# A change to a kernel

A Trainium2 kernel in raw Bass. Each change is traced through the code before it is run; then its result is given, and at the end why.

## The inputs

From the reference program:

~~~python
D_MODEL = 1024
BATCH = 1
SEQ = 256
DEPTH = 2
CHUNK = 64
Q_BLOCK = 128
PLE_DIM = 256
MLA_HEADS = 4
MLA_NOPE = 64
MLA_ROPE = 32
MLA_V = 64
MLA_Q_RANK = 192
MLA_KV_RANK = 128
ROPE_THETA = 10000.0
DIFF_HEADS = 4
DIFF_QK = 64
DIFF_V = 2 * DIFF_QK
SB_HEADS = 4
SB_D = 64
REL_BUCKETS = 32
REL_MAX_DIST = 128
N_EXPERTS = 16
N_GROUPS = 4
EXPERTS_PER_GROUP = N_EXPERTS // N_GROUPS
TOP_K = 2
D_EXPERT = 512
MLA_IN = MLA_Q_RANK + MLA_KV_RANK + MLA_ROPE
DIFF_IN = 2 * DIFF_HEADS * 2 * DIFF_QK + DIFF_HEADS * DIFF_V
SB_IN = 3 * SB_HEADS * SB_D
D_IN = MLA_IN + DIFF_IN + SB_IN
D_MIX = MLA_HEADS * MLA_V + DIFF_HEADS * DIFF_V + SB_HEADS * SB_D
DEEPNORM_ALPHA = (2 * DEPTH) ** 0.25
DEEPNORM_BETA = (8 * DEPTH) ** -0.25
EPS = 1e-5
NEG_INF = -1e30
N_META = 16
GRID_W = 64
BLOCK = 128
FRONT_PAD = BLOCK - N_META
EPS_2 = 1e-6
D_FF = 4 * D_MODEL
A_HEADS = 4
A_DK = 128
A_DV = 128
A_CHUNK = 64
A_CONV = 5
A_QKW = A_HEADS * A_DK
A_VW = A_HEADS * A_DV
B_HEADS = 8
B_KV = 2
def setup_inputs(seed=0):
    out = dict(first_inputs(seed))
    for name, value in second_inputs(seed + 1).items():
        if name != "x":
            out[name + "_2"] = value
    return out
def setup_inputs(seed=0):
    import zlib
    import numpy as np
    out = dict(_drawn_inputs(seed))
    spreads = {}
    factors = {'mla_q_norm': 8.0,
     'mla_kv_norm': 4.355,
     'attn_norm_g_2': 3.746,
     'a_out_norm_g_2': 6.909,
     'b_q_norm_g_2': 8.0,
     'b_k_norm_g_2': 8.0,
     'b_sink_2': 8.0,
     'c_q_norm_g_2': 8.0,
     'c_k_norm_g_2': 8.0}
    for name, (base, spread) in spreads.items():
        noise = np.random.default_rng([zlib.crc32(name.encode()), seed]).standard_normal(out[name].shape)
        drawn = base * np.exp(spread * noise) if base else spread * noise
        out[name] = __import__('jax').numpy.asarray(drawn.astype(out[name].dtype))
    for name, factor in factors.items():
        out[name] = (out[name] * factor).astype(out[name].dtype)
    return out
~~~

## The kernel

This version passes the check below. Parts that the changes do not touch are left out, as marked.

~~~python
import concourse.bass as bass
from concourse import mybir
from contextlib import ExitStack
import numpy as np
import math
F32 = mybir.dt.float32
F32R = mybir.dt.float32r
I32 = mybir.dt.int32
ALU = mybir.AluOpType
ACT = mybir.ActivationFunctionType
AX = mybir.AxisListType
P = 128
DM = 1024
KC = DM // P
S = 256
NT = S // P
# ... lines 17 to 20 left out
EPS = 1e-5
ALPHA = float((2 * DEPTH) ** 0.25)
MLA_H, MLA_NOPE, MLA_ROPE, MLA_V, MLA_QR, MLA_KVR = 4, 64, 32, 64, 192, 128
# ... lines 24 to 26 left out
DIFF_H, DIFF_QK, DIFF_V = 4, 64, 128
# ... lines 28 to 50 left out
N_META, GRID_W, LEVELS = 16, 64, 7
NT2 = NT + 1
LT = S + N_META
EPS2 = 1e-6
D_FF = 4 * DM
A_H, A_D, A_CONV = 4, 128, 5
A_W = A_H * A_D
NA = 3 * A_H
B_H, B_KV, B_HD, B_WIN = 8, 2, 64, 128
B_QW, B_KVW = B_H * B_HD, B_KV * B_HD
C_H, C_KV, C_HD = 8, 2, 128
C_QW, C_KVW = C_H * C_HD, C_KV * C_HD
GRP = 4
CONV_IN = LT + A_CONV - 1
BA = 4 * A_H
KVB = BA + 2 * B_KVW
TOKP = NT2 * P
def rows(t):
    return P if t < NT else N_META
# ... lines 70 to 97 left out
        half, blk = r >> lev & 1, r >> (lev + 1)
# ... lines 99 to 101 left out
    cut = n
# ... lines 103 to 122 left out
SLOT_W = 4096
def program(nc, A, out):
    ctx = ExitStack()
    with ctx:
        def sb(name, n, dt=F32):
            return ctx.enter_context(nc.sbuf_tensor(name, [P, n], dt))
        def sem(name):
            return ctx.enter_context(nc.semaphore(name))
        def sb_pair(name, n):
            at = (nc.sbuf_base + 31) // 32 * 32
            return sb(name, n), nc.alloc_sbuf_tensor_at(name + "_r", [P, n], F32R, offset=at)
        ps = ctx.enter_context(nc.psum_tensor("ps", [P, 8, 512], F32))
        ring, ring_r = sb_pair("ring", NSLOT * SLOT_W)
        consts = sb("consts", CONST1)
        h_t = sb("h", 3 * DM)
        hT_t, hT_r = sb_pair("hT", KC * 272)
        y_t, y_r = sb_pair("y", NT * DM)
# ... lines 140 to 149 stand in the diff
        def C(name):
# ... lines 151 to 159 left out
        bias = bias_t[:, :].rearrange("p (h w) -> p h w", h=DIFF_H)
# ... lines 161 to 163 left out
        def view(a, n, of=arena, **kw):
            v = of[:, a:a + n]
            if kw:
                pat = kw.pop("pat")
                v = v.rearrange(pat, **kw)
            return v
# ... lines 170 to 213 left out
        def tiny(n):
            a = free[0]
            free[0] += n
            return small[:, a:a + n]
        posq_i, rope_n = tiny(NT), tiny(2 * NT * HALF)
        posq = tiny(NT)
        ang = tiny(2 * NT * HALF)
# ... lines 221 to 230 stand in the diff
        posk_i = view(10816, S)
        posk = view(10816 + S, S)
        rel = view(10816 + 2 * S, 384)
# ... lines 234 to 241 left out
        g_sub = prm[:, MLA_QR + MLA_KVR:MLA_QR + MLA_KVR + DIFF_V]
# ... lines 243 to 252 left out
        qkvF = view(3312, NA * TOKP, pat="p (c s) -> p c s", c=NA)
        tz = view(7920, NT2 * A_W, pat="p (t n) -> p t n", t=NT2)
        tqb = view(9456, NT2 * B_QW, pat="p (t n) -> p t n", t=NT2)
        tkvb = view(10992, NT2 * KVB, pat="p (t n) -> p t n", t=NT2)
        cacc = view(11808, 8 * LT, pat="p (c s) -> p c s", c=8)
# ... lines 258 to 264 stand in the diff
            v = ring[:, WORK2 + a:WORK2 + a + n]
            if kw:
                v = v.rearrange(kw.pop("pat"), **kw)
            return v
        def heads(v):
            return v.rearrange("p (h d) -> p h d", h=4)
# ... lines 271 to 274 left out
        X_ = [heads(work(7168 + d * 2048, 512)) for d in range(2)]
        BT = [heads(work(7680 + d * 2048, 512)) for d in range(2)]
        state = [heads(work(10240 + d * 512, 512)) for d in range(2)]
        resid = [heads(work(11264 + d * 512, 512)) for d in range(2)]
# ... lines 279 to 284 stand in the diff
        w_pT = work(3584, 3 * 512, pat="p (b h q) -> p b h q", b=3, h=4)
        cq = view(0, NT * C_QW, pat="p (t n) -> p t n", t=NT)
        ckv = view(2048, NT2 * 2 * C_KVW, pat="p (t n) -> p t n", t=NT2)
        cqr = view(3584, NT * C_QW, pat="p (t n) -> p t n", t=NT)
        ckr = view(5632, NT2 * C_KVW, pat="p (t n) -> p t n", t=NT2)
# ... lines 290 to 319 left out
        ss2, rstd2, tA, tB = tiny2(32), tiny2(32), tiny2(32), tiny2(32)
        beta_t, g_t, sp_t, neg_a = tiny2(24), tiny2(24), tiny2(24), tiny2(8)
        gcl, egc, edec, egl = tiny2(48), tiny2(24), tiny2(24), tiny2(24)
        mx2, nm2, sm2, rs2, sk2 = tiny2(24), tiny2(24), tiny2(24), tiny2(24), tiny2(24)
        gqs = tiny2(P)
        eps2 = tiny2(1)
        beta3 = beta_t.rearrange("p (t c) -> p t c", t=NT2)
        g3 = g_t.rearrange("p (t c) -> p t c", t=NT2)
        sp3 = sp_t.rearrange("p (t c) -> p t c", t=NT2)
# ... lines 329 to 334 left out
        p_alog, p_dt, p_ag, p_bq, p_bk, p_sink, p_cq, p_ck = (row_par(n) for n in (8, 8, A_D, B_HD, B_HD, 8, C_HD, C_HD))
# ... lines 336 to 339 left out
        ab_mm, ab_ev = sem("ab_mm"), sem("ab_ev")
        conv_done, conv_act, sq_ready = sem("conv_done"), sem("conv_act"), sem("sq_ready")
        l2_mm, l2_root, l2_done = sem("l2_mm"), sem("l2_root"), sem("l2_done")
        tok_mm, tok_ev = sem("tok_mm"), sem("tok_ev")
        qn_ready, qT2_mm, qT2_ev = sem("qn_ready"), sem("qT2_mm"), sem("qT2_ev")
        s2_mm, s2_ready, s2_exp = sem("s2_mm"), sem("s2_ready"), sem("s2_exp")
        pT2_mm, pT2_ev, o2_mm, o2_ev = sem("pT2_mm"), sem("pT2_ev"), sem("o2_mm"), sem("o2_ev")
        decay_dve, decay_act, gc_mm = (sem(n) for n in ("decay_dve", "decay_act", "gc_mm"))
# ... lines 348 to 357 left out
        c_mm, c_ev = sem("c_mm"), sem("c_ev")
# ... lines 359 to 398 left out
        out_done = sem("out_done")
# ... lines 400 to 409 stand in the diff
        SCAN = [(s, d, ((2, 0, 1), (1, 0, 2))[d][s]) for s in range(3) for d in range(2)]
        def last_level(t, lev):
            return lev == (3 if t == 2 else LEVELS - 1)
        ATT = [[(t, g) for t in range(NT2) for g in range(B_KV)], [(t, g) for t in range(NT) for g in range(C_KV)]]
# ... lines 414 to 458 left out
        def _(sp):
# ... lines 460 to 537 left out
            for L in range(DEPTH):
# ... lines 539 to 548 left out
                else:
                    sp.wait_ge(f2_mm, 8 * 8)
                    ff_load(L, 0, 1, 0)
# ... lines 552 to 558 stand in the diff
                with sp.Fori(1, FF_TURNS) as i:
# ... lines 560 to 564 left out
                if L == 0:
                    sp.wait_ge(f1_mm, 4 * 7)
                    sp.dma_start(slot(0, KC), cols_of("w_qkv_c", C_QW, 2 * C_KVW)).then_inc(slot_full[0], 16)
# ... lines 568 to 572 left out
        def _(pool):
# ... lines 574 to 576 left out
        def _(pe):
            def mm(o, lhsT, rhs, a, z):
                return pe.matmul(o, lhsT, rhs, start=a, stop=z)
# ... lines 580 to 836 left out
            def attend(which, q, k, v, probs, pTs, kvw, tile_rows):
                steps, base = ATT[which], ATT_BASE[which]
                def score(i):
                    t, g = steps[i]
                    if i > 0:
                        pe.wait_ge(s2_ready, base + i)
                    for hd in range(GRP):
                        ins = mm(ps[0:tile_rows(t), hd, 0:LT], q(t, g, hd), k(g), True, True)
                    ins.then_inc(s2_mm, 1)
                score(0)
                for i, (t, g) in enumerate(steps):
                    r = tile_rows(t)
                    if i + 1 < len(steps):
                        score(i + 1)
                    pe.wait_ge(s2_exp, base + i + 1)
                    for b in range(NT2):
                        for hd in range(GRP):
                            ins = pe.transpose(ps[0:rows(b), 4 + b, hd * P:hd * P + r], probs[i % 2][0:r, hd, cols(b)], ident[0:r, 0:r])
                    ins.then_inc(pT2_mm, 1)
                    pe.wait_ge(pT2_ev, base + i + 1)
                    if i > 0:
                        pe.wait_ge(o2_ev, base + i)
                    for hd in range(GRP):
                        for b in range(NT2):
                            ins = mm(ps[0:r, 7, hd * kvw:(hd + 1) * kvw], pTs[0:rows(b), b, hd, 0:r], v(b, g), b == 0, b == NT2 - 1)
                    ins.then_inc(o2_mm, 1)
            normed_T(0, 0)
            for i, (s, j, t, n) in enumerate(AB_GROUPS):
                if i == 0 or AB_GROUPS[i - 1][0] != s:
                    pe.wait_ge(slot_full[s], ab_full[s])
                if i >= 4:
                    pe.wait_ge(ab_ev, i - 3)
                b = 4 + i % 4
                w = ring[:, s * SLOT_W:s * SLOT_W + KC * (KVB if s == 5 else 512)].rearrange("p (k n) -> p k n", k=KC)
                for k in range(KC):
                    if j is None:
                        ins = mm(ps[0:rows(t), b, 0:n], uT[:, k, cols(t)], w[:, k, 0:n], k == 0, k == KC - 1)
# ... lines 874 to 881 stand in the diff
                ins = pe.transpose(ps[:, 3, cols(t)], tkvb[0:rows(t), t, BA:BA + B_KVW], ident[0:rows(t), 0:rows(t)])
                ins.then_inc(qT2_mm, 1)
# ... lines 884 to 896 stand in the diff
            for t in range(NT2):
                for part in range(2):
# ... lines 899 to 901 left out
                    for hd in range(A_H):
# ... lines 903 to 908 stand in the diff
            mm(ps[:, 0, 24:48], ones[:, :], g_t, True, True).then_inc(gc_mm, 1)
            pe.wait_ge(decay_dve, 3)
# ... lines 911 to 1063 left out
        def _(act):
            chain = [0]
            def link(ins):
                ins.then_inc(act_chain, 1)
                chain[0] += 1
                act.wait_ge(act_chain, chain[0])
# ... lines 1070 to 1227 left out
            act.dma_start(bias_t[:, 0:CONST.shape[1] - CONST2], A["consts"][:, CONST2:]).then_inc(const2_load, 16)
# ... lines 1229 to 1231 left out
            act.dma_start(h[0:N_META, NT, :], A["meta"]).then_inc(const2_load, 16)
            def squares(n):
                for t in range(NT2):
                    link(act.activation(sq_junk, h[:, t, :], ACT.Square, scale=DM ** -0.5, accum_out=ss2[:, t:t + 1]))
                act.activation(tA[:, 0:1], ss2[:, 0:1], ACT.Copy).then_inc(sq_done, 1)
            def to_yT(n, tiles):
                for t in range(tiles):
                    for half in range(2 if t < NT else 1):
# ... lines 1240 to 1242 left out
                            ins = copy(uT[:, 4 * half:4 * half + 4, cols(t)], ps[:, 2 * t + half, :].rearrange("p (c s) -> p c s", c=4))
# ... lines 1244 to 1250 stand in the diff
                    r = tile_rows(t)
                    act.wait_ge(s2_ready, base + i + 1)
                    if which == 0:
                        act.activation(sk2[0:r, 4 * i:4 * i + 4], sk2[0:r, 4 * i:4 * i + 4], ACT.Exp)
                    for hd in range(GRP):
                        c = 4 * i + hd
                        ins = act.activation(probs[i % 2][0:r, hd, :], probs[i % 2][0:r, hd, :], ACT.Exp,
                                             bias=nm2[0:r, c:c + 1], accum_out=sm2[0:r, c:c + 1])
                    ins.then_inc(s2_exp, 1)
                exps(0)
                for i, (t, g) in enumerate(steps):
                    r = tile_rows(t)
                    if i + 1 < len(steps):
                        exps(i + 1)
                    act.wait_ge(pT2_mm, base + i + 1)
# ... lines 1266 to 1271 stand in the diff
                if i == 0:
# ... lines 1273 to 1275 left out
                if j is not None:
                    e = A_CONV // 2
                    copy(xc[:, 4 * s + j, e:e + N_META], ps[:, b, S:LT])
                    ins = copy(xc[:, 4 * s + j, e + N_META:e + LT], ps[:, b, 0:S])
                else:
# ... lines 1281 to 1312 stand in the diff
            act.activation(edec, edec, ACT.Exp).then_inc(decay_act, 1)
            step = 0
            for ti, t in enumerate((2, 0, 1)):
                for d in range(2):
                    act.wait_ge(dec_arg, 2 * ti + d + 1)
                    act.activation(T_[d], T_[d], ACT.Exp).then_inc(dec_exp, 1)
                for d in range(2):
                    act.wait_ge(t_mm, 2 * ti + d + 1)
                    copy(T_[d], heads(ps[:, 6 + d, :])).then_inc(t_ev, 1)
                for lev in range(1, 4 if t == 2 else LEVELS):
                    for d in range(2):
                        act.wait_ge(x_mm, step + 1)
                        copy(X_[d], heads(ps[:, 2 + d, :])).then_inc(x_ev, 1)
                        step += 1
            act.activation(tz, tz, ACT.Silu).then_inc(z_silu, 1)
# ... lines 1328 to 1362 left out
            for i, (s, t, c0) in enumerate(C_GROUPS):
                act.wait_ge(c_mm, i + 1)
                dst = cq[:, t, c0:c0 + 512] if s else ckv[0:rows(t), t, :]
# ... lines 1366 to 1371 left out
            for g in range(C_KV):
                copy(cKT[:, g, :], ps[:, 4 + g, 0:LT]).then_inc(qT2_ev, 1)
# ... lines 1374 to 1377 left out
        def _(dve):
            chain = [0]
            def link(ins):
                ins.then_inc(dve_chain, 1)
                chain[0] += 1
                dve.wait_ge(dve_chain, chain[0])
            def tt(o, a, b, op):
                return dve.tensor_tensor(o, a, b, op)
            def ts(o, a, s1, s2, op0, op1=ALU.bypass):
                return dve.tensor_scalar(o, a, s1, s2, op0, op1)
# ... lines 1388 to 1400 stand in the diff
            dve.tensor_copy(posq, posq_i.bitcast(I32)).then_inc(dve_chain, 1)
            chain[0] += 1
            link(dve.tensor_copy(posk, posk_i.bitcast(I32)))
# ... lines 1404 to 1415 left out
            ts(ang, ang, -PI_IN, PI_IN, ALU.max, ALU.min).then_inc(ang_ready, 1)
# ... lines 1417 to 1425 left out
            with dve.Fori(0, NEDGE // 2) as e:
                for d in range(2):
                    a, _ = CAT["t5_edge"]
# ... lines 1429 to 1435 left out
            for l in range(DEPTH):
# ... lines 1437 to 1442 left out
                dve.tensor_copy(rope_m[:, 64:66], lam).then_inc(lam_ready, 1)
                dve.wait_ge(u_ev, NU * l + 2)
                lat_q, lat_k = u1[:, :, 0:MLA_QR], u1[:, :, MLA_QR:MLA_QR + MLA_KVR]
# ... lines 1446 to 1453 stand in the diff
                    if t == 0:
# ... lines 1455 to 1503 left out
                for t in range(NT):
# ... lines 1505 to 1513 left out
                    ts(nm[:, 8 * t:8 * t + 8], mx[:, 8 * t:8 * t + 8], -1.0, None, ALU.mult).then_inc(s_ready, 1)
# ... lines 1515 to 1523 left out
                for t in range(NT):
                    dve.wait_ge(o_mm, 4 * l + 3 + t)
                    o = y[:, t, 256:768].rearrange("p (h d) -> p h d", h=DIFF_H)
# ... lines 1527 to 1537 stand in the diff
                dve.wait_ge(z_log, l + 1)
                stt(zt, zm, 0.0, zt, ALU.max, ALU.add).then_inc(z_sp, 1)
                dve.wait_ge(z_sum, l + 1)
                tt(zm, zm, ps[:, 4:8, 0:384], ALU.subtract).then_inc(z_arg, 1)
                def layer_norm(n, add):
                    dve.wait_ge(ln_load, 32 * (n + 1))
                    for t in range(NT):
                        for half in range(2):
                            c = slice(half * 512, half * 512 + 512)
# ... lines 1547 to 1556 stand in the diff
                    dve.wait_ge(ln_done, 2 * (n + 1))
                    dve.tensor_copy(rope_m[:, 0:1], h[:, 0, 0:1]).then_inc(ln_used, 1)
# ... lines 1559 to 1692 left out
            def normed(n, g_, split=False):
# ... lines 1694 to 1698 left out
                for t in range(NT2):
                    for half in range(2 if t < NT else 1):
# ... lines 1701 to 1704 left out
                        shape = [P, 4, P] if t < NT else [P, KC, N_META]
                        tt(uT[:, k, cols(t)], src, g_[:, k].unsqueeze(2).to_broadcast(shape), ALU.mult).then_inc(uT_full if split else uT_ev, 1)
                if split:
                    for i, (k, c) in enumerate(UT_PIECES):
                        dve.wait_ge(uT_hi_ev, 5 * (n // 2) + i + 1)
                        tt(uT_lo[:, k, c], uT[:, k, c], uT_hi[:, k, c].bitcast(F32), ALU.subtract).then_inc(uT_ev, 1)
            def add_tiles(tiles, wait, bank):
                for half in range(2):
                    for t in range(tiles):
                        wait(half, t)
# ... lines 1715 to 1721 stand in the diff
                    r = tile_rows(t)
                    c = slice(4 * i, 4 * i + 4)
                    dve.wait_ge(s2_mm, base + i + 1)
                    if i >= 2:
                        dve.wait_ge(pT2_mm, base + i - 1)
                    if which == 0:
                        for hd in range(GRP):
                            slope = 2.0 ** (-8.0 * (4 * g + hd + 1) / B_H)
                            ins = stt(probs[i % 2][0:r, hd, :], C(f"neg_dist{t}")[0:r, :], slope, ps[0:r, hd, 0:LT], ALU.mult, ALU.add)
                        link(ins)
                        link(dve.tensor_reduce(mx2[0:r, c], probs[i % 2][0:r, :, :], AX.X, ALU.max))
                        link(tt(mx2[0:r, c], mx2[0:r, c], p_sink[0:r, 4 * g:4 * g + 4], ALU.max))
                        link(tt(sk2[0:r, c], p_sink[0:r, 4 * g:4 * g + 4], mx2[0:r, c], ALU.subtract))
                    else:
                        link(dve.tensor_copy(probs[i % 2][0:r, :, :], ps[0:r, 0:4, 0:LT]))
                        link(dve.tensor_reduce(mx2[0:r, c], probs[i % 2][0:r, :, :], AX.X, ALU.max))
                    ts(nm2[0:r, c], mx2[0:r, c], -1.0, None, ALU.mult).then_inc(s2_ready, 1)
                masked(0)
                for i, (t, g) in enumerate(steps):
                    if i + 1 < len(steps):
                        masked(i + 1)
                    r = tile_rows(t)
                    c = slice(4 * i, 4 * i + 4)
                    dve.wait_ge(s2_exp, base + i + 1)
                    if which == 0:
                        link(tt(sm2[0:r, c], sm2[0:r, c], sk2[0:r, c], ALU.add))
                    link(dve.reciprocal(rs2[0:r, c], sm2[0:r, c]))
                    dve.wait_ge(o2_mm, base + i + 1)
# ... lines 1750 to 1772 stand in the diff
            dve.memset(xc[:, :, CONV_IN - 2:CONV_IN], 0.0)
            dve.memset(qkvF[:, :, LT:TOKP], 0.0)
            dve.memset(tz[:, NT, :], 0.0)
            dve.memset(tqb[:, NT, :], 0.0)
# ... lines 1777 to 1806 stand in the diff
                link(ts(a, xc[:, c, 0:LT], conv_w[:, c, 0:1], None, ALU.mult))
                for j in range(1, A_CONV):
                    ins = stt(a, xc[:, c, j:j + LT], conv_w[:, c, j:j + 1], a, ALU.mult, ALU.add)
# ... lines 1810 to 1835 stand in the diff
            step = 0
            shape4 = [P, A_H, P]
            incl = [C("tri_le").unsqueeze(1).to_broadcast(shape4), C("tri_ge").unsqueeze(1).to_broadcast(shape4)]
# ... lines 1839 to 1842 left out
            for ti, t in enumerate((2, 0, 1)):
                for d in range(2):
                    c = slice(t * 8 + d * 4, t * 8 + d * 4 + 4)
                    link(tt(BT[d], incl[d], g_t[:, c].unsqueeze(2).to_broadcast(shape4), ALU.mult))
                    tt(X_[d], eye, beta_t[:, c].unsqueeze(2).to_broadcast(shape4), ALU.mult).then_inc(row_in, 1)
# ... lines 1848 to 1876 left out
            for i, (s, d, t) in enumerate(SCAN):
# ... lines 1878 to 1881 left out
                if s > 0:
# ... lines 1883 to 1885 left out
                    tt(resid[d], resid[d], bc(beta_t), ALU.mult).then_inc(r_ready, 1)
                    link(tt(BT[d], heads(ps[:, 2 + d, :]), bc(egc), ALU.mult))
                    link(tt(O, O, BT[d], ALU.add))
                else:
                    tt(resid[d], vtok[:, t, :, :], bc(beta_t), ALU.mult).then_inc(r_ready, 1)
                if s < 2:
# ... lines 1892 to 1894 left out
                    dve.tensor_copy(tB[:, 0:1], kdec[d][:, 0, 0:1]).then_inc(kdec_ready, 1)
# ... lines 1896 to 1899 left out
                if s == 0:
                    dve.tensor_copy(state[d], heads(ps[:, d, :])).then_inc(st_ready, 1)
# ... lines 1902 to 1911 stand in the diff
                n = FF_N[L]
                normed(2 * L + 1, mlp_g[:, L, :], split=True)
                if L == 0:
                    dve.memset(tA[:, 0:1], 0.0).then_inc(f2_ev, KC)
                    dve.memset(tA[:, 1:2], 0.0).then_inc(f1_relu, 4)
                    dve.memset(tA[:, 2:3], 0.0).then_inc(f1_ev, 8)
                link(dve.memset(accT, 0.0))
                def low_part(U, n, d, q):
                    dve.wait_ge(hi_ready, U + 1)
                    tt(ff_unit(ring_r, d, q), ff_unit(ring, d, q), ff_hi[n % HI_BUFS].bitcast(F32), ALU.subtract).then_inc(lo_ready, 1)
                def squares_of_relu(j, d):
# ... lines 1923 to 1926 left out
                    tt(fh_lo[d][:, :, 0:FF_N[L]], fh[d][:, :, 0:FF_N[L]], fh_hi[d][:, :, 0:FF_N[L]].bitcast(F32), ALU.subtract).then_inc(f1_ev, 4)
# ... lines 1928 to 1949 left out
            def add_tiles_back(L):
                for t in range(FF_TILES[L]):
                    for half in range(2):
                        dve.wait_ge(back_mm, 6 * L + 2 * t + half + 1)
                        c = slice(half * 512, half * 512 + 512)
                        r = rows(t)
                        tt(h[0:r, t, c], h[0:r, t, c], ps[0:r, 2 * t + half, :], ALU.add).then_inc(h_ready, 1)
# ... lines 1957 to 1963 stand in the diff
                xe = x.rearrange("p h (d two) -> p h d two", two=2)
# ... lines 1965 to 1982 stand in the diff
# ... lines 1983 to 2023 left out
~~~

## The check

Each version is built for the chip and then run in the instruction-level simulator with its race detector on. The run must end, and the outputs must be finite and agree with the reference within bounds. A version can fail by a data race, a semaphore race, a deadlock, NaN or inf, wrong values, a read of memory that it has not written, or a refusal by the build. The simulator fills memory that was never written with NaN and refuses most reads of bytes that still belong to an earlier tile.

## Change 1, to the kernel above

~~~diff
--- before.py
+++ after.py
@@ -140,10 +140,10 @@
         ln_par = sb("ln_par", 2 * DM)
         bias_t = sb("bias", DIFF_H * 384)
         arena_at = (nc.sbuf_base + 31) // 32 * 32
-        arena, arena_r = sb_pair("arena", 14000)
+        arena, arena_r = sb_pair("arena", 13984)
         FF_HI = 10880
         ff_hi_r = nc.alloc_sbuf_tensor_at("ff_hi_r", [P, 2 * UNIT], F32R, offset=arena_at + 4 * FF_HI)
-        small = sb("small", 760)
+        small = sb("small", 770)
         prm = sb("prm", MLA_QR + MLA_KVR + DIFF_V + 4 * DIFF_QK)
         ones = sb("ones", P)
         small2 = sb("small2", 671)
@@ -221,10 +221,10 @@
         rope_cs = tiny(2 * NT * HALF)
         rope_m = tiny(128)
         k_rot = tiny(NT * MLA_ROPE)
-        ssq, rstd, rs_a, rs_xh = tiny(4), tiny(4), tiny(4), tiny(4)
+        ssq, rstd, rs_a = tiny(8), tiny(8), tiny(8)
         mx, nm, sm, rs = tiny(16), tiny(16), tiny(16), tiny(16)
         lam, lam_e = tiny(2), tiny(2)
-        bn6, mv2 = tiny(12), tiny(2)
+        bn6, mv2 = tiny(12), tiny(2 * NT)
         scores, sel = tiny(NT * NE), tiny(NT * NE)
         r6, gs, gm1, gf, gl = tiny(NT * NG * 6), tiny(NT * NG), tiny(NT), tiny(NT * NG), tiny(NT)
         gate_t = tiny(NT * NE)
@@ -258,7 +258,6 @@
         ktok = view(0, NT2 * A_W, pat="p (t h d) -> p t h d", t=NT2, h=A_H)
         vtok = view(1536, NT2 * A_W, pat="p (t h d) -> p t h d", t=NT2, h=A_H)
         yb = tqb
-        sq_w = cacc.rearrange("p c s -> p (c s)")[:, 0:B_QW]
         qp = y_t[:, 0:NT2 * B_QW].rearrange("p (t n) -> p t n", t=NT2)
         WORK2 = 2 * SLOT_W
         def work(a, n, **kw):
@@ -279,6 +278,7 @@
         vnew = [heads(work(12288 + d * 512, 512)) for d in range(2)]
         kdec = [heads(work(13312 + d * 512, 512)) for d in range(2)]
         oacc = work(14336, NT2 * A_W, pat="p (t n) -> p t n", t=NT2)
+        sq_w = work(2 * SLOT_W, NT2 * (B_QW + B_KVW), pat="p (h d) -> p h d", d=B_HD)
         qpT = work(0, 4 * LT, pat="p (h s) -> p h s", h=4)
         kpT = work(1088, LT)
         w_prob = [work(1408 + i * 1088, 4 * LT, pat="p (h w) -> p h w", h=4) for i in range(2)]
@@ -400,10 +400,10 @@
         MOE_TURNS = NE // 2
         FF_TURNS = D_FF // 512 // 2
         AB_GROUPS = [(s, j, None, P) for s in range(3) for j in range(4)] \
-            + [(s, None, t, n) for s, n in ((3, A_W), (4, B_QW), (5, KVB)) for t in range(NT2)]
+            + [(s, None, t, n) for s, n in ((5, KVB), (4, B_QW), (3, A_W)) for t in range(NT2)]
         NAB = len(AB_GROUPS)
         AB_LAST = [max(i for i, g in enumerate(AB_GROUPS) if g[0] == s) + 1 for s in range(6)]
-        C_GROUPS = [(4, t, 0) for t in range(NT)] + [(5, t, 512) for t in range(NT)] + [(0, t, C_QW) for t in range(NT2)]
+        C_GROUPS = [(4 + half, t, 512 * half) for t in range(NT) for half in range(2)] + [(0, t, C_QW) for t in range(NT2)]
         NCG = len(C_GROUPS)
         UNITS = [(t, d) for t in (2, 0, 1) for d in range(2)]
         LEVEL_STEPS = [(t, lev, d) for t in (2, 0, 1) for lev in range(1, 4 if t == 2 else LEVELS) for d in range(2)]
@@ -552,7 +552,7 @@
                     ff_load(L, 1, 0, 1)
                     ff_load(L, 1, 1, 1)
                     for half in range(2):
-                        sp.wait_ge(c_mm, NT * (half + 1))
+                        sp.wait_ge(c_mm, 2 * NT - 1 + half)
                         sp.dma_start(slot(4 + half, KC), cols_of("w_out_c", half * 512, 512)).then_inc(slot_full[4 + half], 16)
                     sp.wait_ge(c_mm, NCG)
                     ff_load(L, 0, 0, 0)
@@ -874,8 +874,14 @@
                     else:
                         ins = mm(ps[:, b, 0:LT], w[:, k, j * P:(j + 1) * P], uT[:, k, :], k == 0, k == KC - 1)
                 ins.then_inc(ab_mm, 1)
+            for c in range(2 * A_H):
+                pe.wait_ge(sq_ready, c + 1)
+                if c >= 4:
+                    pe.wait_ge(l2_root, c - 3)
+                mm(ps[:, c % 4, 0:LT], ones[:, :], cacc[:, c, :], True, True).then_inc(l2_mm, 1)
             pe.wait_ge(ab_ev, NAB)
             pe.wait_ge(qn_ready, 1)
+            pe.wait_ge(l2_root, 2 * A_H)
             for t in range(NT2):
                 for hp in range(4):
                     ins = pe.transpose(ps[:, t, hp * P:hp * P + rows(t)], qp[0:rows(t), t, hp * P:(hp + 1) * P], ident[0:rows(t), 0:rows(t)])
@@ -884,13 +890,6 @@
             pe.wait_ge(qT2_ev, 4)
             attend(0, lambda t, g, hd: qpT[64 * g:64 * g + 64, hd, cols(t)], lambda g: kpT[64 * g:64 * g + 64, :],
                    lambda b, g: tkvb[0:rows(b), b, BA + B_KVW + g * B_HD:BA + B_KVW + (g + 1) * B_HD], w_prob, w_pT, B_HD, rows)
-            for c in range(2 * A_H):
-                pe.wait_ge(sq_ready, c + 1)
-                if c >= 4:
-                    pe.wait_ge(l2_root, c - 3)
-                elif c == 0:
-                    pe.wait_ge(s2_ready, len(ATT[0]))
-                mm(ps[:, c % 4, 0:LT], ones[:, :], cacc[:, c, :], True, True).then_inc(l2_mm, 1)
             pe.wait_ge(l2_done, 2 * A_H)
             pe.wait_ge(pT2_ev, len(ATT[0]))
             pe.wait_ge(o2_ev, len(ATT[0]))
@@ -903,6 +902,7 @@
                         ins = pe.transpose(ps[:, 4 + n % 4, hd * P:(hd + 1) * P], qkvF[:, (1 + part) * A_H + hd, t * P:(t + 1) * P], ident)
                     ins.then_inc(tok_mm, 1)
             pe.wait_ge(decay_dve, 2)
+            pe.wait_ge(s2_ready, len(ATT[0]))
             for t in range(NT2):
                 for d in range(2):
                     mm(ps[:, 0, t * 8 + d * 4:t * 8 + d * 4 + 4], C("tri_le" if d == 0 else "tri_ge"), g3[:, t, d * 4:d * 4 + 4], True, True)
@@ -1244,7 +1244,7 @@
                         else:
                             ins = copy(uT[:, :, cols(t)], ps[:, 4, 0:KC * N_META].rearrange("p (c s) -> p c s", c=KC))
                         ins.then_inc(yT_ev, 1)
-            def attend(which, probs, pTs, tile_rows):
+            def attend(which, probs, pTs, tile_rows, between=None):
                 steps, base = ATT[which], ATT_BASE[which]
                 def exps(i):
                     t, g = steps[i]
@@ -1266,6 +1266,8 @@
                     for b in range(NT2):
                         ins = copy(pTs[0:rows(b), b, :, 0:r], heads(ps[0:rows(b), 4 + b, :])[:, :, 0:r])
                     ins.then_inc(pT2_ev, 1)
+                    if between:
+                        between(i)
             act.wait_ge(const2_load, 80)
             squares(0)
             for i, (s, j, t, n) in enumerate(AB_GROUPS):
@@ -1281,32 +1283,37 @@
                     dst = {3: tz, 4: tqb, 5: tkvb}[s]
                     ins = copy(dst[0:rows(t), t, 0:n], ps[0:rows(t), b, 0:n])
                 ins.then_inc(ab_ev, 1)
+                c = i - 2
+                if 0 <= c < NA:
+                    act.wait_ge(conv_done, c + 1)
+                    act.activation(qkvF[:, c, 0:S], cacc[:, c % 8, N_META:LT], ACT.Silu)
+                    act.activation(qkvF[:, c, S:LT], cacc[:, c % 8, 0:N_META], ACT.Silu).then_inc(conv_act, 1)
+                c -= NA
+                if c == 0:
+                    act.wait_ge(conv_act, NA)
+                if 0 <= c < 2 * A_H:
+                    act.activation(cacc[:, c, :], qkvF[:, c, 0:LT], ACT.Square).then_inc(sq_ready, 1)
+            for c in range(2 * A_H):
+                act.wait_ge(l2_mm, c + 1)
+                act.activation(cacc[:, c, :], ps[:, c % 4, 0:LT], ACT.Sqrt, bias=eps2).then_inc(l2_root, 1)
             act.wait_ge(qT2_mm, 3)
             for t in range(NT2):
                 copy(qpT[:, :, cols(t)], heads(ps[:, t, :])[:, :, 0:rows(t)]).then_inc(qT2_ev, 1)
             copy(kpT, ps[:, 3, 0:LT]).then_inc(qT2_ev, 1)
-            attend(0, w_prob, w_pT, rows)
-            for c in range(NA):
-                act.wait_ge(conv_done, c + 1)
-                act.activation(qkvF[:, c, 0:S], cacc[:, c % 8, N_META:LT], ACT.Silu)
-                act.activation(qkvF[:, c, S:LT], cacc[:, c % 8, 0:N_META], ACT.Silu).then_inc(conv_act, 1)
-            act.wait_ge(conv_act, NA)
-            for c in range(2 * A_H):
-                act.activation(cacc[:, c, :], qkvF[:, c, 0:LT], ACT.Square).then_inc(sq_ready, 1)
-            for c in range(2 * A_H):
-                act.wait_ge(l2_mm, c + 1)
-                act.activation(cacc[:, c, :], ps[:, c % 4, 0:LT], ACT.Sqrt, bias=eps2).then_inc(l2_root, 1)
+            def decays(i):
+                if i == 1:
+                    act.wait_ge(decay_dve, 1)
+                    for t in range(NT2):
+                        r = rows(t)
+                        act.activation(beta3[0:r, t, :], tkvb[0:r, t, 0:8], ACT.Sigmoid)
+                    link(act.activation(neg_a, p_alog, ACT.Exp))
+                    link(act.activation(tA[:, 0:24], sp_t, ACT.Abs))
+                    link(act.activation(tA[:, 0:24], tA[:, 0:24], ACT.Exp, scale=-1.0))
+                    act.activation(tA[:, 0:24], tA[:, 0:24], ACT.Ln, bias=1.0).then_inc(decay_act, 1)
+            attend(0, w_prob, w_pT, rows, decays)
             for n in range(6):
                 act.wait_ge(tok_mm, n + 1)
                 copy((ktok, vtok)[n % 2][:, n // 2, :, :], heads(ps[:, 4 + n % 4, :])).then_inc(tok_ev, 1)
-            act.wait_ge(decay_dve, 1)
-            for t in range(NT2):
-                r = rows(t)
-                act.activation(beta3[0:r, t, :], tkvb[0:r, t, 0:8], ACT.Sigmoid)
-            link(act.activation(neg_a, p_alog, ACT.Exp))
-            link(act.activation(tA[:, 0:24], sp_t, ACT.Abs))
-            link(act.activation(tA[:, 0:24], tA[:, 0:24], ACT.Exp, scale=-1.0))
-            act.activation(tA[:, 0:24], tA[:, 0:24], ACT.Ln, bias=1.0).then_inc(decay_act, 1)
             act.wait_ge(decay_dve, 3)
             act.activation(egc, gcl[:, 0:24], ACT.Exp)
             act.activation(egl, gcl[:, 24:48], ACT.Exp)
@@ -1388,13 +1395,13 @@
             def stt(o, a, s, b, op0, op1, acc=None):
                 return dve.scalar_tensor_tensor(o, a, s, b, op0, op1, accum_out=acc)
             def rsqrt(o, x, n):
-                a, xh = rs_a[:, 0:n], rs_xh[:, 0:n]
+                newton(o, x, rs_a[:, 0:n])
+            def newton(o, x, a):
                 link(ts(o.bitcast(I32), x.bitcast(I32), 1, None, ALU.logical_shift_right))
                 link(ts(o.bitcast(I32), o.bitcast(I32), -1.0, float(0x5F3759DF), ALU.mult, ALU.add))
-                link(ts(xh, x, -0.5, None, ALU.mult))
-                for _ in range(4):
-                    link(tt(a, o, o, ALU.mult))
-                    link(tt(a, a, xh, ALU.mult))
+                for _ in range(3):
+                    link(stt(a, o, -0.5, x, ALU.mult, ALU.mult))
+                    link(tt(a, a, o, ALU.mult))
                     link(stt(o, a, 1.5, o, ALU.add, ALU.mult))
             dve.wait_ge(const_load, 16)
             dve.wait_ge(pos_load, 48)
@@ -1446,8 +1453,8 @@
                 for t in range(NT):
                     link(stt(cqn[:, t, :], lat_q[:, t, :], 1.0 / MLA_QR, lat_q[:, t, :], ALU.mult, ALU.mult, ssq[:, t:t + 1]))
                     link(stt(ckn[:, t, :], lat_k[:, t, :], 1.0 / MLA_KVR, lat_k[:, t, :], ALU.mult, ALU.mult, ssq[:, 2 + t:3 + t]))
-                link(ts(ssq, ssq, EPS, None, ALU.add))
-                rsqrt(rstd, ssq, 4)
+                link(ts(ssq[:, 0:4], ssq[:, 0:4], EPS, None, ALU.add))
+                rsqrt(rstd[:, 0:4], ssq[:, 0:4], 4)
                 for t in range(NT):
                     link(stt(cqn[:, t, :], lat_q[:, t, :], rstd[:, t:t + 1], g_qn, ALU.mult, ALU.mult))
                     ins = stt(ckn[:, t, :], lat_k[:, t, :], rstd[:, 2 + t:3 + t], g_kvn, ALU.mult, ALU.mult)
@@ -1527,11 +1534,16 @@
                     dve.tensor_copy(o.rearrange("p h d -> p (h d)"), ps[:, 4 + t, :]).then_inc(o_ev, 1)
                     dve.wait_ge(o_ev, 4 * l + 3 + t)
                     for hd in range(DIFF_H):
-                        link(stt(rope_m, o[:, hd, :], 1.0 / DIFF_V, o[:, hd, :], ALU.mult, ALU.mult, ssq[:, hd:hd + 1]))
-                    link(ts(ssq, ssq, EPS, None, ALU.add))
-                    rsqrt(rstd, ssq, 4)
+                        i = 4 * t + hd
+                        link(stt(rope_m, o[:, hd, :], 1.0 / DIFF_V, o[:, hd, :], ALU.mult, ALU.mult, ssq[:, i:i + 1]))
+                link(ts(ssq, ssq, EPS, None, ALU.add))
+                rsqrt(rstd, ssq, 8)
+                for t in range(NT):
+                    o = y[:, t, 256:768].rearrange("p (h d) -> p h d", h=DIFF_H)
                     for hd in range(DIFF_H):
-                        link(stt(o[:, hd, :], o[:, hd, :], rstd[:, hd:hd + 1], g_sub, ALU.mult, ALU.mult))
+                        i = 4 * t + hd
+                        ins = stt(o[:, hd, :], o[:, hd, :], rstd[:, i:i + 1], g_sub, ALU.mult, ALU.mult)
+                link(ins)
                 dve.tensor_copy(rope_m[:, 0:1], rstd[:, 0:1]).then_inc(prm_used, 1)
                 dve.wait_ge(z_mm, l + 1)
                 tt(zm, ps[:, 0:4, 0:384], C("sb_mask").unsqueeze(1).to_broadcast([P, SB_H, 384]), ALU.add).then_inc(z_ready, 1)
@@ -1547,10 +1559,11 @@
                             link(stt(h[:, t, c], h[:, t, c], ALPHA, add(t, half), ALU.mult, ALU.add))
                         for half in range(2):
                             link(dve.bn_stats(bn6[:, 6 * half:6 * half + 6], h[:, t, half * 512:half * 512 + 512]))
-                        link(dve.bn_aggr(mv2, bn6))
-                        link(ts(ssq[:, 0:1], mv2[:, 1:2], EPS, None, ALU.add))
-                        rsqrt(rstd[:, 0:1], ssq[:, 0:1], 1)
-                        link(ts(h[:, t, :], h[:, t, :], mv2[:, 0:1], rstd[:, 0:1], ALU.subtract, ALU.mult))
+                        link(dve.bn_aggr(mv2[:, 2 * t:2 * t + 2], bn6))
+                    link(ts(ssq[:, 0:NT], mv2.rearrange("p (t k) -> p t k", k=2)[:, :, 1], EPS, None, ALU.add))
+                    rsqrt(rstd[:, 0:NT], ssq[:, 0:NT], NT)
+                    for t in range(NT):
+                        link(ts(h[:, t, :], h[:, t, :], mv2[:, 2 * t:2 * t + 1], rstd[:, t:t + 1], ALU.subtract, ALU.mult))
                         link(tt(h[:, t, :], h[:, t, :], ln_g, ALU.mult))
                         ins = tt(h[:, t, :], h[:, t, :], ln_b, ALU.add)
                         ins.then_inc(ln_done, 1)
@@ -1715,7 +1728,7 @@
                         c = slice(half * 512, half * 512 + 512)
                         r = rows(t)
                         tt(h[0:r, t, c], h[0:r, t, c], ps[0:r, bank(half, t), :], ALU.add).then_inc(h_ready, 1)
-            def attend(which, probs, dst, kvw, tile_rows):
+            def attend(which, probs, dst, kvw, tile_rows, between=None):
                 steps, base = ATT[which], ATT_BASE[which]
                 def masked(i):
                     t, g = steps[i]
@@ -1750,23 +1763,25 @@
                     o = dst[0:r, t, 4 * g * kvw:4 * (g + 1) * kvw].rearrange("p (h d) -> p h d", h=GRP)
                     tt(o, ps[0:r, 7, 0:4 * kvw].rearrange("p (h d) -> p h d", h=GRP),
                        rs2[0:r, c].unsqueeze(2).to_broadcast([r, GRP, kvw]), ALU.mult).then_inc(o2_ev, 1)
+                    if between:
+                        between(i)
             def rsqrt2(o, x, n):
-                a, xh = tA[:, 0:n], tB[:, 0:n]
-                link(ts(o.bitcast(I32), x.bitcast(I32), 1, None, ALU.logical_shift_right))
-                link(ts(o.bitcast(I32), o.bitcast(I32), -1.0, float(0x5F3759DF), ALU.mult, ALU.add))
-                link(ts(xh, x, -0.5, None, ALU.mult))
-                for _ in range(4):
-                    link(tt(a, o, o, ALU.mult))
-                    link(tt(a, a, xh, ALU.mult))
-                    link(stt(o, a, 1.5, o, ALU.add, ALU.mult))
-            def head_norm(o, x, g_, junk, n, d, r, ss, rst):
-                shape = [r, n, d]
-                link(tt(junk, x, x, ALU.mult))
-                link(dve.tensor_reduce(ss[0:r, :], junk, AX.X, ALU.add))
-                link(ts(ss, ss, 1.0 / d, EPS2, ALU.mult, ALU.add))
-                rsqrt2(rst, ss, n)
-                link(tt(x, x, rst[0:r, :].unsqueeze(2).to_broadcast(shape), ALU.mult))
-                link(tt(o, x, g_[0:r, :].unsqueeze(1).to_broadcast(shape), ALU.mult))
+                newton(o, x, tA[:, 0:n])
+            def head_norms(items):
+                c = 0
+                for o, x, g_, junk, r in items:
+                    for hd in range(x.shape[1]):
+                        ins = stt(junk[:, hd, :], x[:, hd, :], 1.0 / x.shape[2], x[:, hd, :], ALU.mult, ALU.mult, ss2[0:r, c:c + 1])
+                        c += 1
+                link(ins)
+                link(ts(ss2[:, 0:c], ss2[:, 0:c], EPS2, None, ALU.add))
+                rsqrt2(rstd2[:, 0:c], ss2[:, 0:c], c)
+                c = 0
+                for o, x, g_, junk, r in items:
+                    for hd in range(x.shape[1]):
+                        ins = stt(o[:, hd, :], x[:, hd, :], rstd2[0:r, c:c + 1], g_[0:r, :], ALU.mult, ALU.mult)
+                        c += 1
+                link(ins)
             dve.wait_ge(const2_load, 80)
             normed(0, attn_g[:, 0, :])
             dve.memset(xc[:, :, 0:2], 0.0)
@@ -1777,30 +1792,8 @@
             dve.memset(ss2, 1.0)
             link(dve.memset(tkvb[:, NT, :], 0.0))
             dve.memset(small2[:, free2[0]:free2[0] + 1], 0.0).then_inc(pad_zero, 1)
-            dve.wait_ge(ab_ev, NAB)
-            link(ts(gqs[:, 0:B_HD], p_bq, B_HD ** -0.5, None, ALU.mult))
-            for t in range(NT2):
-                x = tqb[:, t, :].rearrange("p (h d) -> p h d", d=B_HD)
-                junk = sq_w.rearrange("p (h d) -> p h d", d=B_HD)
-                link(tt(junk, x, x, ALU.mult))
-                link(dve.tensor_reduce(ss2[:, 0:8], junk, AX.X, ALU.add))
-                x = tkvb[:, t, BA:BA + B_KVW].rearrange("p (h d) -> p h d", d=B_HD)
-                link(tt(junk[:, 0:2, :], x, x, ALU.mult))
-                link(dve.tensor_reduce(ss2[:, 8:10], junk[:, 0:2, :], AX.X, ALU.add))
-                link(ts(ss2[:, 0:10], ss2[:, 0:10], 1.0 / B_HD, EPS2, ALU.mult, ALU.add))
-                rsqrt2(rstd2[:, 0:10], ss2[:, 0:10], 10)
-                x2 = tkvb[:, t, BA:BA + B_KVW].rearrange("p (h d) -> p h d", d=B_HD)
-                link(tt(x2, x2, rstd2[:, 8:10].unsqueeze(2).to_broadcast([P, 2, B_HD]), ALU.mult))
-                link(tt(x2, x2, p_bk.unsqueeze(1).to_broadcast([P, 2, B_HD]), ALU.mult))
-                x = tqb[:, t, :].rearrange("p (h d) -> p h d", d=B_HD)
-                link(tt(x, x, rstd2[:, 0:8].unsqueeze(2).to_broadcast([P, B_H, B_HD]), ALU.mult))
-                for g in range(B_KV):
-                    o = qp[:, t, :].rearrange("p (h g d) -> p h g d", g=B_KV, d=B_HD)[:, :, g, :]
-                    ins = tt(o, x[:, 4 * g:4 * g + 4, :], gqs[:, 0:B_HD].unsqueeze(1).to_broadcast([P, 4, B_HD]), ALU.mult)
-                    link(ins)
-            dve.tensor_copy(tA[:, 0:1], rstd2[:, 0:1]).then_inc(qn_ready, 1)
-            attend(0, w_prob, yb, B_HD, rows)
             for c in range(NA):
+                dve.wait_ge(ab_ev, c + 1)
                 if c >= 8:
                     dve.wait_ge(conv_act, c - 7)
                 a = cacc[:, c % 8, :]
@@ -1810,26 +1803,42 @@
                     if j < A_CONV - 1:
                         link(ins)
                 ins.then_inc(conv_done, 1)
-            link(dve.memset(beta_t, 0.0))
-            link(dve.memset(g_t, 0.0))
-            link(dve.memset(sp_t, 0.0))
+            dve.wait_ge(ab_ev, 4 * 3 + 2 * NT2)
+            link(ts(gqs[:, 0:B_HD], p_bq, B_HD ** -0.5, None, ALU.mult))
+            w_q, w_k = [], []
             for t in range(NT2):
-                r = rows(t)
-                ins = tt(sp3[0:r, t, :], tkvb[0:r, t, 8:16], p_dt[0:r, :], ALU.add)
-                link(ins)
-            dve.tensor_copy(tB[:, 0:1], sp_t[:, 0:1]).then_inc(decay_dve, 1)
-            for c in range(2 * A_H):
-                dve.wait_ge(l2_root, c + 1)
-                link(dve.reciprocal(cacc[:, c, :], cacc[:, c, :]))
-                stt(qkvF[:, c, 0:LT], qkvF[:, c, 0:LT], A_D ** -0.5 if c < A_H else 1.0, cacc[:, c, :], ALU.mult, ALU.mult).then_inc(l2_done, 1)
-            dve.wait_ge(decay_act, 1)
-            link(stt(tA[:, 0:24], sp_t, 0.0, tA[:, 0:24], ALU.max, ALU.add))
-            link(ts(neg_a, neg_a, -1.0, None, ALU.mult))
-            for t in range(NT2):
-                r = rows(t)
-                ins = tt(g3[0:r, t, :], tA[0:r, 8 * t:8 * t + 8], neg_a[0:r, :], ALU.mult)
-                link(ins)
-            dve.tensor_copy(tB[:, 0:1], g_t[:, 0:1]).then_inc(decay_dve, 1)
+                x = tqb[:, t, :].rearrange("p (g h d) -> p g h d", g=B_KV, d=B_HD)
+                o = qp[:, t, :].rearrange("p (h g d) -> p g h d", g=B_KV, d=B_HD)
+                for g in range(B_KV):
+                    w_q.append((o[:, g], x[:, g], gqs[:, 0:B_HD], sq_w[:, 8 * t + 4 * g:8 * t + 4 * g + 4, :], P))
+                x = tkvb[:, t, BA:BA + B_KVW].rearrange("p (h d) -> p h d", d=B_HD)
+                w_k.append((x, x, p_bk, sq_w[:, 8 * NT2 + 2 * t:8 * NT2 + 2 * t + 2, :], P))
+            head_norms(w_q + w_k)
+            dve.tensor_copy(tA[:, 0:1], rstd2[:, 0:1]).then_inc(qn_ready, 1)
+            def delta_inputs(i):
+                if i == 0:
+                    link(dve.memset(beta_t, 0.0))
+                    link(dve.memset(g_t, 0.0))
+                    link(dve.memset(sp_t, 0.0))
+                    for t in range(NT2):
+                        r = rows(t)
+                        ins = tt(sp3[0:r, t, :], tkvb[0:r, t, 8:16], p_dt[0:r, :], ALU.add)
+                        link(ins)
+                    dve.tensor_copy(tB[:, 0:1], sp_t[:, 0:1]).then_inc(decay_dve, 1)
+                for c in range(2 * i, min(2 * i + 2, 2 * A_H)):
+                    dve.wait_ge(l2_root, c + 1)
+                    link(dve.reciprocal(cacc[:, c, :], cacc[:, c, :]))
+                    stt(qkvF[:, c, 0:LT], qkvF[:, c, 0:LT], A_D ** -0.5 if c < A_H else 1.0, cacc[:, c, :], ALU.mult, ALU.mult).then_inc(l2_done, 1)
+                if i == 2:
+                    dve.wait_ge(decay_act, 1)
+                    link(stt(tA[:, 0:24], sp_t, 0.0, tA[:, 0:24], ALU.max, ALU.add))
+                    link(ts(neg_a, neg_a, -1.0, None, ALU.mult))
+                    for t in range(NT2):
+                        r = rows(t)
+                        ins = tt(g3[0:r, t, :], tA[0:r, 8 * t:8 * t + 8], neg_a[0:r, :], ALU.mult)
+                        link(ins)
+                    dve.tensor_copy(tB[:, 0:1], g_t[:, 0:1]).then_inc(decay_dve, 1)
+            attend(0, w_prob, yb, B_HD, rows, delta_inputs)
             dve.wait_ge(gc_mm, 1)
             link(dve.tensor_copy(gcl, ps[:, 0, 0:48]))
             tt(edec, gcl[:, 24:48], gcl[:, 0:24], ALU.subtract).then_inc(decay_dve, 1)
@@ -1902,10 +1911,10 @@
                 elif s == 1:
                     tt(state[d], state[d], heads(ps[:, d, :]), ALU.add).then_inc(st_ready, 1)
             dve.wait_ge(z_silu, 1)
+            head_norms([(heads(oacc[:, t, :]), heads(oacc[:, t, :]), p_ag, (BT[0], BT[1], X_[0])[t], P) for t in range(NT2)])
             for t in range(NT2):
-                x = heads(oacc[:, t, :])
-                head_norm(x, x, p_ag, BT[0], A_H, A_D, P, ss2[:, 0:4], rstd2[:, 0:4])
-                link(tt(oacc[:, t, :], oacc[:, t, :], tz[:, t, :], ALU.mult))
+                ins = tt(oacc[:, t, :], oacc[:, t, :], tz[:, t, :], ALU.mult)
+            link(ins)
             dve.tensor_copy(tB[:, 0:1], oacc[:, 0, 0:1]).then_inc(mix2_ready, 1)
             add_tiles(NT2, lambda half, t: dve.wait_ge(wo_mm, 3 * half + t + 1), lambda half, t: 3 * half + t)
             def feed_forward(L):
@@ -1957,7 +1966,6 @@
             feed_forward(0)
             normed(2, attn_g[:, 1, :])
             link(ts(gqs, p_cq, C_HD ** -0.5, None, ALU.mult))
-            dve.wait_ge(c_ev, NCG)
             cos_a = C("ax_cos").rearrange("p (t d) -> p t d", t=NT2)
             sin_a = C("ax_sin").rearrange("p (t d) -> p t d", t=NT2)
             def axial(o, x, t, n, r):
@@ -1965,18 +1973,16 @@
                 oe = o.rearrange("p h (d two) -> p h d two", two=2)
                 c, s = (a[0:r, t, :].unsqueeze(1).to_broadcast([r, n, 64]) for a in (cos_a, sin_a))
                 link(rotate(oe[:, :, :, 0], oe[:, :, :, 1], xe[:, :, :, 0], xe[:, :, :, 1], c, s, crt[0:r, 0:n, :]))
-            junk = view(3584, C_QW, pat="p (h d) -> p h d", d=C_HD)
-            for t in range(NT):
-                x = cq[:, t, :].rearrange("p (h d) -> p h d", d=C_HD)
-                o = cqr[:, t, :].rearrange("p (h d) -> p h d", d=C_HD)
-                head_norm(x, x, gqs, o, C_H, C_HD, P, ss2[:, 0:8], rstd2[:, 0:8])
+            c_q = [(cqr[:, t, :].rearrange("p (h d) -> p h d", d=C_HD), cq[:, t, :].rearrange("p (h d) -> p h d", d=C_HD)) for t in range(NT)]
+            c_k = [tuple(v[0:rows(t), t, 0:C_KVW].rearrange("p (h d) -> p h d", d=C_HD) for v in (ckr, ckv)) for t in range(NT2)]
+            dve.wait_ge(c_ev, 2 * NT)
+            head_norms([(x, x, gqs, o, P) for o, x in c_q])
+            for t, (o, x) in enumerate(c_q):
                 axial(o, x, t, C_H, P)
-            for t in range(NT2):
-                r = rows(t)
-                x = ckv[0:r, t, 0:C_KVW].rearrange("p (h d) -> p h d", d=C_HD)
-                o = ckr[0:r, t, :].rearrange("p (h d) -> p h d", d=C_HD)
-                head_norm(x, x, p_ck, o, C_KV, C_HD, r, ss2[:, 0:2], rstd2[:, 0:2])
-                axial(o, x, t, C_KV, r)
+            dve.wait_ge(c_ev, NCG)
+            head_norms([(x, x, p_ck, o, rows(t)) for t, (o, x) in enumerate(c_k)])
+            for t, (o, x) in enumerate(c_k):
+                axial(o, x, t, C_KV, rows(t))
             dve.tensor_copy(tA[:, 0:1], rstd2[:, 0:1]).then_inc(qn_ready, 1)
             attend(1, c_prob, cq, C_HD, rows)
             add_tiles(NT, lambda half, t: dve.wait_ge(wo_mm, 6 + 2 * half + t + 1), lambda half, t: 3 * half + t)
~~~

### Trace

1. The hunks in order.
- Arena 14000→13984 columns, `small` 760→770.
- `ssq, rstd, rs_a` become 8 wide, `rs_xh` goes, `mv2` becomes 4 wide.
- `sq_w` leaves `cacc` for the ring: `work(2 * SLOT_W, 1920)`.
- AB_GROUPS: token-major groups ordered 5, 4, 3. C_GROUPS: interleaved by tile.
- SP: `c_mm` waits become `2 * NT - 1 + half`.
- PE: eight l2 matmuls (banks 0-3) move before the q transposes, which now also wait on `l2_root` 8. `s2_ready` moves before the gc matmuls (bank 0).
- ACT: `between` hook. Silu and Square move into the AB loop, the Sqrt loop comes right after it, and the decay work moves to `decays(1)`.
- DVE: `newton`, batched norms, batched layer norm, `head_norms`. Conv starts per `ab_ev`. `delta_inputs` runs inside `attend`.
- DVE tail: `oacc` norm and axial norms are batched, with `c_ev` waits split.

2. Space. `cacc` is 11808 + 8·272 = 13984, exactly the new arena. The tiny totals grow by 8 (24 columns against four 4-wide = 16) and by 2 for `mv2`, so by 10, which is 770 − 760. In bytes the arena loses 64 and `small` gains 40. UNIT stands in left-out lines, so the end of `ff_hi_r` at 10880 + 2·UNIT cannot be formed.

3. `sq_w`: does it land on live weights? WORK2 = 8192, plus 8192 gives ring columns 16384 to 18303, inside slot 4 (16384 to 20479). The DVE writes it after `dve.wait_ge(ab_ev, 4 * 3 + 2 * NT2)` = 18. Groups 12-14 are slot 5 and 15-17 are slot 4, so the evacuation of group 17 means slot 4's matmuls are complete. Slot 3, still read by groups 18-20, ends at 16383. SP's loads in this phase are left out. The ordering against PE closes.

4. Conv pipelining. DVE conv `c` waits `ab_ev` ≥ c+1. Group i = 4s+j writes `xc[:, 4 * s + j, ...]` and its second copy increments, so channel c is ready at count c+1.
- First trip: at i = 2 ACT waits `conv_done` 1, for which the DVE needs `ab_ev` 1, given at i = 0.
- Middle: conv 8 waits `conv_act` 1 before overwriting `cacc` row 0. ACT gives it at i = 2.
- Last: i = 13 does c = 11 and `conv_act` reaches 12.

PE's `ab_ev` i−3 waits are met, since ACT increments `ab_ev` before it blocks on conv. No cycle appears here.

5. The Square part of the same ACT loop. How many trips does it get? The lines are `c = i - 2`, then `c -= NA`, then `if 0 <= c < 2 * A_H:` with `then_inc(sq_ready, 1)`. With NA = 12 the final c is i − 14.

Count the groups. The first comprehension gives 3·4 = 12. The second gives three slots times NT2 = 3 tiles, 9. NAB = 21, so i runs from 0 to 20.
- i = 14: c = 0, `act.wait_ge(conv_act, NA)` is met at 12, Square 0, `sq_ready` = 1.
- i = 17: c = 3, `sq_ready` = 4.
- i = 20: c = 6, `sq_ready` = 7.

The loop ends here. Square 7 would need i = 21, which does not exist. The removed loop `for c in range(2 * A_H): act.activation(cacc[:, c, :], qkvF..., ACT.Square).then_inc(sq_ready, 1)` issued eight. The added text has only the one Square line, and the loop after it begins with `act.wait_ge(l2_mm, c + 1)`.

6. Who needs the eighth? PE runs `for c in range(2 * A_H): pe.wait_ge(sq_ready, c + 1)`.
- c = 0 to 3: waits 1 to 4 met, matmuls to banks 0-3, `l2_mm` = 4.
- c = 4: `sq_ready` 5 is met; `l2_root` ≥ 1 comes from ACT's Sqrt of c = 0, which follows the AB loop and needs `l2_mm` 1. Met.
- c = 6: `sq_ready` 7 and `l2_root` 3 are met, so `l2_mm` = 7.
- c = 7: `pe.wait_ge(sq_ready, 8)` with `sq_ready` at 7. Not met.

ACT does Sqrt 0 to 6, `l2_root` = 7, then stops at `act.wait_ge(l2_mm, 8)`, which only PE's matmul 7 can raise. ACT has no further Square ahead of that wait or after it in the printed text. The DVE, after `head_norms`, enters `attend` and stops at `dve.wait_ge(s2_mm, base + 1)`, behind PE's scores. All three are stuck for good.

Can a left-out line supply the missing count? In the version before, the eight Squares matched the eight PE waits one to one, and each count was the order for one row of `cacc`. No printed line elsewhere increments `sq_ready`.

7. Is anything met before that point? The l2 matmuls use banks 0-3 and AB uses 4-7, so ACT's reads of banks 4-7 do not share a bank with them. Matmul 4 into bank 0 waits `l2_root` 1, after ACT read bank 0. `cacc` row c is squared in place after `conv_act` 12: all convs and Silus on it are over, and the DVE does not touch `cacc` again before `l2_root`.

`head_norms` fills 8·3 + 2·3 = 30 columns of `ss2`, of 32. `newton` uses `tA[:, 0:30]`. Rows t = NT of `tqb` and `tkvb` are memset, so zero sums plus EPS2 stay finite. Each `stt` takes SBUF operands and a `[r, 1]` scalar. The VectorE page warns that a statistic used by the next DVE operation as a scalar is stale without a semaphore; here `link(ins)` and the links inside `newton` stand between the sums and their use.

The `qp` permutation agrees with the old one: `o[:, g]` takes heads h of group g from `x[:, g]`, index 4g+h.

8. Earlier code in run order: `newton` with three steps computes a = −0.5·o·x·o, then (a + 1.5)·o, a correct rsqrt iteration. Three steps from the 0x5F3759DF start reach about fp32 rounding. `ssq` columns 0 to 7 are written for both tiles before `rsqrt(rstd, ssq, 8)`. In the first norm only `[:, 0:4]` is used, all written. In `layer_norm`, `mv2` as `(t k)` with index 1 picks the two variances, and `bn6` is reused after a link. Nothing fails here.

9. Later places, briefly. C_GROUPS puts slot 4 at indices 0 and 2 and slot 5 at 1 and 3, so `c_mm` 3 and 4 release them, equal to 2·NT − 1 + half. `c_ev` 4 covers all of `cq`. `decays(1)` needs `decay_dve` 1 from `delta_inputs(0)`, which depends on nothing later in ACT. These are never reached.

10. Weighing. The only certain fault is the Square count: 21 groups with an offset of 2 + 12 leave seven trips where eight are needed. It is independent of schedule. PE would wait on `sq_ready` 8 while ACT waits on `l2_mm` 8 and the DVE on `s2_mm`. No build rule or earlier race was found ahead of it. The forecast is a hang.

Verdict before the run: it deadlocks (chance of passing: 3 in 100).

### Result

The version deadlocked.

~~~text
DeadlockException: Deadlock detected!
simulate(): machine quiescent with 29 timeline(s) still parked — deadlock:
  core 0 I-11511: parked on SemWait { wait: SyncWait { sync_type: semaphore, id: 119, ant_name: Some("s2_mm"), wait_mode: sem_ge_imm, wait_value: Some(1), wait_reg: None }, receive_overhead_ns: 7 }
  core 0 I-12892: parked on SemWait { wait: SyncWait { sync_type: semaphore, id: 96, ant_name: Some("barrier_Pool_Activation_PE_DVE_SP_gather"), wait_mode: sem_ge_imm, wait_value: Some(4), wait_reg: None }, receive_overhead_ns: 8 }
[cut]
~~~

## Trying a fix

Steps 5 and 6 hold: the printed `s2_mm` wait for 1 is the DVE behind PE, which needs `sq_ready` 8 while `c = i - 2` yields seven Squares; other parked lines are cut. A repair must supply Square 7; offset 1 fits, since 1 + 12 + 8 = 21.

~~~diff
--- before.py
+++ after.py
@@ -1284,5 +1284,5 @@
                     ins = copy(dst[0:rows(t), t, 0:n], ps[0:rows(t), b, 0:n])
                 ins.then_inc(ab_ev, 1)
-                c = i - 2
+                c = i - 1
                 if 0 <= c < NA:
                     act.wait_ge(conv_done, c + 1)
~~~

With `c = i - 1`, Silus run at i = 1 to 12 and Squares at i = 13 to 20, so `sq_ready` reaches 8. `conv_done` c + 1 needs only `ab_ev` c + 1, already raised at i = c, and `conv_act` is 12 before the first Square. No space changes. The remaining risk is a fault in the attention hooks, batched norms or left-out loads, which the hang hid; the printed counts there close. Chance of passing: 83 in 100.

The patched version passed the check.

The run confirms that eight Squares end the hang and that nothing behind it fails in the simulator; the patched version was not run on a chip. The patch cures the fault and gives up one group of slack between convolution and Silu. Two wordings need correcting. A barrier line is printed beside `s2_mm`. And `conv_done` needs more than `ab_ev`: from c = 8 the DVE also waits for `conv_act` c - 7. By the code, an extra Square of c = 7 after the group loop and ahead of the Sqrt loop would serve too.

## Why change 1 failed

The rule is that a wait for a count which no issued or reachable increment can raise never ends; it follows from the code. Before the change a loop of its own over `range(2 * A_H)` issued the Squares, with the same bound as PE's waits. The Trainium skill's page on debugging hangs lists unsatisfiable semaphore waits as a usual cause, so a chip would hang too (not run).

The trace in hindsight. The forecast was right. Step 5 decided it and step 6 followed the stop through the engines. Two remarks in step 7 are false, though the verdict does not rest on them. `cacc` row c is not squared in place: the Square reads `qkvF[:, c, 0:LT]` and writes `cacc[:, c, :]`. Not each `stt` takes a `[r, 1]` scalar: in the sums of `head_norms` the scalar is the immediate `1.0 / x.shape[2]`, and the one-column `ss2` slice is the accumulator output. Left-out lines limited step 2 (`UNIT`, hence the end of `ff_hi_r`) and step 3 (the loads issued by SP in that phase), and both said so. The patched version differs from the failing one only in the offset, now `i - 1`. Its pass shows no failure from these places in the simulator, nor from the accuracy of `newton` in step 8 or the `c_mm` counts in step 9. No second fault was named, and none appeared.

To carry over. When a loop of its own is folded into another loop at an index offset, check that the host loop's last index less the offset still reaches the last item, and compare the number of increments with the highest value that the other engine waits for.
